# A change to a kernel

A Trainium2 kernel in Tile. Each change is traced through the code before it is run; then its result is given, and at the end why.

## The inputs

From the reference program:

~~~python
D_MODEL = 1024
BATCH = 1
SEQ = 512
DEPTH = 1
GRID_W = 64
CTX_LEN = 256
NA_HEAD_DIM = 64
N_NA_HEADS = (D_MODEL // 2) // NA_HEAD_DIM
NA_WIDTH = N_NA_HEADS * NA_HEAD_DIM
NA_WIN_H = 8
NA_WIN_W = 16
NA_QBLOCK_W = 16
NA_KSPAN_W = NA_QBLOCK_W + NA_WIN_W
ROPE_BASE = 10000.0
HG_DK = 128
HG_DV = 128
N_HG_HEADS = (D_MODEL // 2) // HG_DV
HG_KEY_WIDTH = N_HG_HEADS * HG_DK
HG_WIDTH = N_HG_HEADS * HG_DV
HG_CHUNK = 32
MIX_WIDTH = NA_WIDTH + HG_WIDTH
IN_COLS = 3 * NA_WIDTH + 3 * HG_KEY_WIDTH + 2 * HG_WIDTH
N_EXPERTS = 16
EC_CAPACITY_FACTOR = 2
D_EXPERT = ((8 * D_MODEL // 3 + 63) // 64) * 64
RMS_EPS = 1e-6
kernel_name = 'hybrid_na_hgrn2_ec_diffusion_block'
_drawn_inputs = setup_inputs
def setup_inputs(seed: int = 0) -> dict:
    key = jax.random.key(seed)
    ks = jax.random.split(key, 19)
    nrm = jax.random.normal
    d = D_MODEL
    f32 = jnp.float32
    return {
        'x': nrm(ks[0], (BATCH, SEQ, d), f32),
        'c': nrm(ks[1], (BATCH, d), f32),
        'ctx': nrm(ks[2], (BATCH, CTX_LEN, d), f32),
        'c_ctx': nrm(ks[3], (d,), f32),
        'w_mod': 0.5 * d ** -0.5 * nrm(ks[4], (DEPTH, d, 6 * d), f32),
        'b_mod': 0.01 * nrm(ks[5], (DEPTH, 6 * d), f32),
        'g_pre1': 1.0 + 0.05 * nrm(ks[6], (DEPTH, d), f32),
        'g_post1': 1.0 + 0.05 * nrm(ks[7], (DEPTH, d), f32),
        'g_pre2': 1.0 + 0.05 * nrm(ks[8], (DEPTH, d), f32),
        'g_post2': 1.0 + 0.05 * nrm(ks[9], (DEPTH, d), f32),
        'w_in': d ** -0.5 * nrm(ks[10], (DEPTH, d, IN_COLS), f32),
        'w_out': MIX_WIDTH ** -0.5 * nrm(ks[11], (DEPTH, MIX_WIDTH, d), f32),
        'na_rpb': 0.1 * nrm(ks[12], (DEPTH, N_NA_HEADS, 2 * NA_WIN_H - 1, 2 * NA_WIN_W - 1), f32),
        'hg_lb_logits': 0.5 * nrm(ks[13], (DEPTH + 1, HG_KEY_WIDTH), f32),
        'hg_norm': 1.0 + 0.05 * nrm(ks[14], (DEPTH, HG_DV), f32),
        'w_router': d ** -0.5 * nrm(ks[15], (DEPTH, d, N_EXPERTS), f32),
        'w_gate': d ** -0.5 * nrm(ks[16], (DEPTH, N_EXPERTS, d, D_EXPERT), f32),
        'w_up': d ** -0.5 * nrm(ks[17], (DEPTH, N_EXPERTS, d, D_EXPERT), f32),
        'w_down': D_EXPERT ** -0.5 * nrm(ks[18], (DEPTH, N_EXPERTS, D_EXPERT, d), f32),
    }
def setup_inputs(seed=0):
    import zlib
    import numpy as np
    out = dict(_drawn_inputs(seed))
    spreads = {}
    factors = {'g_post2': 3.807, 'na_rpb': 3.149}
    for name, (base, spread) in spreads.items():
        noise = np.random.default_rng([zlib.crc32(name.encode()), seed]).standard_normal(out[name].shape)
        drawn = base * np.exp(spread * noise) if base else spread * noise
        out[name] = jnp.asarray(drawn.astype(out[name].dtype))
    for name, factor in factors.items():
        out[name] = (out[name] * factor).astype(out[name].dtype)
    return out
~~~

## The kernel

This version passes the check below. Parts that the changes do not touch are left out, as marked.

~~~python
from contextlib import ExitStack
import numpy as np
import concourse.bass as bass
import concourse.tile as tile
from concourse import mybir
from concourse._compat import with_exitstack
F32 = mybir.dt.float32
F32R = mybir.dt.float32r
U32 = mybir.dt.uint32
I32 = mybir.dt.int32
AF = mybir.ActivationFunctionType
OP = mybir.AluOpType
PSUM = bass.MemoryType.PSUM
D = 1024
KT = D // 128
SEQ = 512
CTX = 256
NT = SEQ + CTX
GW = 64
NCB = 4
HG = 4
CH = 32
NE = 16
CAP = 64
DE = 2752
EPS = 1e-6
BIG = 1e30
COLS = {"qn": 0, "kn": 512, "vn": 1024, "qh": 1536, "zf": 2048, "zb": 2560, "ih": 3072, "gh": 3584}
C_ID = 0
C_IOTA = 128
C_RC = C_IOTA + 64
C_RS = C_RC + 512
C_WIN = C_RS + 512
C_MF = C_WIN + 96
C_MB = C_MF + 128
C_XF = C_MB + 128
C_XB = C_XF + 192
NCONST = C_XB + 192
N_SMALL = 48
# ... lines 40 to 46 left out
    pos = np.where((dd < 32)[:, None], (t // GW)[None, :], (t % GW)[None, :]).astype(np.float32)
# ... lines 48 to 52 left out
    for v, (j, c0) in enumerate(((0, 0), (1, 8), (3, 32))):
# ... lines 54 to 60 left out
    same = s // CH == k // CH
# ... lines 62 to 72 left out
def earlier():
    p = np.arange(128)
    r, q = (p // 16)[:, None], p[:, None]
    rt, qt = (p // 16)[None, :], p[None, :]
    m = [rt <= r] * 3 + [qt < q] + [rt < r] * 3
    return np.stack(m, axis=1).astype(np.float32)
def token_order():
    p = np.arange(128)
    return np.concatenate([(p // 16) * GW + 16 * j + p % 16 for j in range(4)])
@with_exitstack
def moe_block(ctx: ExitStack, tc: tile.TileContext, I, out, dbg=None):
    nc = tc.nc
    dbg = dbg or {}
    V, S, G, T = nc.vector, nc.scalar, nc.gpsimd, nc.tensor
    def pool(name, bufs=1, side=None, space=None):
        kw = {"reuse_waits": "tile"}
        if side:
            kw["side"] = side
        if space:
            kw["space"] = space
        cm = tc.tile_pool(name=name, bufs=bufs, **kw)
        return cm, cm.__enter__()
    def close(cm):
        cm.__exit__(None, None, None)
    dram = tc.dram_tile
    NSLOT = 18
    heap_cm, heap = pool("heap", side="left")
    def big(shape, name, dt=F32):
        return heap.tile(list(shape), dt, name=name, tag="h8", bufs=NSLOT)
    ps = ctx.enter_context(tc.tile_pool(name="ps", bufs=1, space=PSUM))
    def pst(shape, tag, bufs):
        return ps.tile(list(shape), F32, name=tag, tag=tag, bufs=bufs)
    def mmt(shape=(128, 512)):
        return pst(shape, "mm", 2)
    def aux(shape=(128, 512)):
        return pst(shape, "aux", 4)
    def otl(shape=(128, 512)):
        return pst(shape, "o", 2)
    side, side2 = [], []
    def tick(n=1, of=side):
        for _ in range(n):
            while of:
                try:
                    next(of[0])
                    break
                except StopIteration:
                    of.pop(0)
    def slot(n=3):
        tick(n)
        tick(1, side2)
    def drain():
        while side2:
            tick(1, side2)
        while side:
            tick()
    cst_cm, cst = pool("cst", side="left")
    cc = cst.tile([128, C_RC], F32, name="cc")
    small = cst.tile([128, N_SMALL], F32, name="small")
    nc.sync.dma_start(small, I["small"])
    nc.sync.dma_start(cc, I["consts"][:, 0:C_RC])
    ident = cc[:, C_ID:C_ID + 128]
    pm05 = cst.tile([128, 8], F32, name="pm05")
    G.memset(pm05, -0.5)
    sc32 = cst.tile([128, KT, 32], F32, name="sc32")
    G.memset(sc32, 0.0)
    zero1 = cst.tile([128, 1], F32, name="zero1")
    G.memset(zero1, 0.0)
    zero = zero1.to_broadcast([128, 256])
    one1 = cst.tile([128, 1], F32, name="one1")
    G.memset(one1, 1.0)
    one_r = one1.to_broadcast([128, 256])
    rows = big((128, 2, 2, 512), "rows")
    G.memset(rows, 0.0)
    onec = cst.tile([128, 2], F32, name="onec")
    G.memset(onec, 0.0)
    G.memset(onec[0:64, 1:2], 1.0)
    thirty = cst.tile([128, 2], F32, name="thirty")
    G.memset(thirty, D ** 0.5)
    G.memset(thirty[64:128, 0:1], 1.0)
    def rnorm_of(ss0, ss1, rs):
        V.tensor_scalar(rs, ss0, ss1, D * EPS, op0=OP.add, op1=OP.add)
        G.tensor_tensor(rs, rs, pm05[:, 0:1], op=OP.pow)
    def rstd_of(ss, rs, n, of=D):
        V.tensor_scalar(rs, ss, 1.0 / of, EPS, op0=OP.mult, op1=OP.add)
        G.tensor_tensor(rs, rs, pm05[:, 0:n], op=OP.pow)
    e_cm, ep = pool("early", side="right")
    xt = []
    def load_x(i):
        if i % 2 == 0:
            load_x.two = big((128, 2, D), f"x{i}")
        x = load_x.two[:, i % 2]
        src = I["x"][i * 128:(i + 1) * 128, :] if i < 4 else I["ctx"][(i - 4) * 128:(i - 3) * 128, :]
        nc.sync.dma_start(x, src)
        xt.append(x)
# ... lines 167 to 175 left out
    def load(u):
        if u < len(ulist):
            name, half = ulist[u]
            c0 = COLS[name] + 256 * half
            raws[u] = big((128, KT, 256), "wraw")
            nc.sync.dma_start(raws[u], I["w_in"][:, c0:c0 + 256].rearrange("(k p) c -> p k c", p=128))
    def split(u):
        if u < len(ulist):
            raw = raws.pop(u)
            hi = big((128, KT, 256), "whi", F32R)
            lo = big((128, KT, 256), "wlo", F32R)
            S.activation(hi, raw, AF.Copy)
            V.tensor_sub(lo, raw, hi.bitcast(F32))
            wparts[u] = hi, lo
    def begin(u):
        split(u + 1)
        load(u + 2)
        return wparts.pop(u)
    load(0)
    sgc = cst.tile([128, 16], F32, name="sgc")
# ... lines 196 to 198 left out
    ss = cst.tile([128, 6], F32, name="ss")
    rs = cst.tile([128, 6], F32, name="rs")
    junk = ep.tile([128, D], F32, name="junk")
    def norm_x(i):
        S.activation(junk, xt[i], AF.Square, accum_out=ss[:, i:i + 1])
        rstd_of(ss[:, i:i + 1], rs[:, i:i + 1], 1)
        V.tensor_scalar(xt[i], xt[i], rs[:, i:i + 1], None, op0=OP.mult)
    def load_half(b):
        wm = []
        for k in range(KT):
            if k % 2 == 0:
                wm2 = big((128, 2, 2, 512), "wm")
            wm.append(wm2[:, k % 2])
            nc.sync.dma_start(wm[k], I["w_mod"][k * 128:(k + 1) * 128, 0:2048].rearrange(
                "p (n c) -> p n c", n=2)[:, :, 512 * b:512 * b + 512])
        return wm
    def mod_half(pm, wm, k):
        for n in range(4):
            T.matmul(pm[32 * n:32 * n + 32, :], sc32[:, k, :], wm[k][:, n // 2, (n % 2) * 256:(n % 2) * 256 + 256],
                     start=(k == 0), stop=(k == KT - 1), tile_position=(0, 32 * n))
# ... lines 219 to 225 left out
    xT = [ep.tile([128, NT], F32, name=f"xT{k}") for k in range(KT)]
# ... lines 227 to 235 left out
    tab = big((128, NCONST - C_RC), "tab")
    nc.sync.dma_start(tab, I["consts"][:, C_RC:])
    def const(c, n):
        return tab[:, c - C_RC:c - C_RC + n]
    modT = cst.tile([128, 2, 16], F32, name="modT")
    hs = cst.tile([128, 2, 8], F32, name="hs")
    def mod_columns(b, pm):
        m1 = ep.tile([128, 256], F32, name=f"m1{b}")
# ... lines 244 to 248 left out
            def at(a):
                return a.rearrange("p (v b n q) -> p b v q n", v=2, b=2, n=2)[:, b]
# ... lines 251 to 255 left out
    hc = [big((128, 8, 256), f"hc{i}", F32R) for i in range(2)]
    def hT(i, k, t0, t1):
        if t0 < 512:
            return hl[i][k // 4][:, k % 4, t0:t1]
        return hc[i][:, k, t0 - 512:t1 - 512]
    def modulated(s, ks, t0, t1):
        for k in ks:
            x = xT[k][:, t0:t1]
            V.tensor_scalar(x, x, hs[:, s, k:k + 1], modT[:, s, k:k + 1], op0=OP.mult, op1=OP.add)
        for k in ks:
            x = xT[k][:, t0:t1]
            S.activation(hT(0, k, t0, t1), x, AF.Copy)
            V.tensor_sub(hT(1, k, t0, t1), x, hT(0, k, t0, t1).bitcast(F32))
    gate = big((128, 4, HG, 128), "gate")
    p2 = [[mmt((128, 2, 256)) for _ in range(2)], [aux((128, 2, 256)) for _ in range(2)]]
    def w2(u):
        return wparts[u]
    def gates(u, k):
        for n, (wx, hx) in enumerate(((0, 0), (1, 0), (0, 1))):
            for t in range(4):
                T.matmul(p2[u][t // 2][:, t % 2], hT(hx, k, t * 128, t * 128 + 128), w2(u)[wx][:, k, :],
                         start=(k == 0 and n == 0 and t % 2 == 0), stop=(k == KT - 1 and n == 2),
                         skip_group_check=True)
# ... lines 279 to 295 left out
        for t2 in range(2):
# ... lines 297 to 311 left out
    lb = cst.tile([128, HG], F32, name="lb")
    omlb = cst.tile([128, HG], F32, name="omlb")
    lt = cst.tile([128, 4, HG], F32, name="lt")
# ... lines 315 to 321 left out
    V.tensor_scalar(omlb, lb, -1.0, 1.0, op0=OP.mult, op1=OP.add)
    def feat(w, f, t0, t1):
        p = mmt((128, t1 - t0))
        a = slice(f * 128, f * 128 + 128)
        n = 0
        for k in range(KT):
            for wx, hx in ((0, 0), (0, 1), (1, 0)):
                T.matmul(p, w[wx][:, k, a], hT(hx, k, t0, t1), start=(n == 0), stop=(n == 3 * KT - 1))
                n += 1
        return p
    def toks(w, t0, p):
        n = 0
        for k in range(KT):
            for wx, hx in ((0, 0), (0, 1), (1, 0)):
                T.matmul(p, hT(hx, k, t0, t0 + 128), w[wx][:, k, :], start=(n == 0), stop=(n == 3 * KT - 1))
                n += 1
    for i in range(2):
        nc.sync.dma_start(rows[0:97:32, i], I["rows"][i])
    modd = dram([2, 4, 512], F32, name="modd")
    def mod_rest(rows):
        for b in range(2):
            part = big((128, 2048), "part")
# ... lines 344 to 363 left out
    hgn = gp.tile([128, 128], F32, name="hgn")
    nc.sync.dma_start(hgn, I["hg_norm"].to_broadcast([128, 128]))
    mixh = big((128, HG, 4, 128), "mixh")
    side2.append(mod_rest(rows))
    rows = None
    def t2k(name, shape=(128, 512)):
        return gp.tile(list(shape), F32, name=name, tag="t2k", bufs=6)
# ... lines 371 to 375 left out
    at = []
    for d in range(2):
        a = gp.tile([128, 4, 128], F32, name=f"at{d}")
# ... lines 379 to 382 left out
    rst = gp.tile([128, 512], F32, name="rst")
    G.memset(rst, 1.0)
    G.memset(rst[:, 0:512:CH], 0.0)
    def block_order(dst, src):
        return dst.rearrange("p j (r q) -> p r j q", q=16), src.rearrange("p (r j q) -> p r j q", r=8, j=4)
    def chunks(a):
        return a.rearrange("p (n c) -> p n c", c=CH)
    def hgrn_head(h, fks, q, v):
        X = {}
        for d in range(2):
            X[d] = {}
        for d in range(2):
            x, fk = X[d], fks[d]
            x["bb"] = bb = gp.tile([128, NT], F32, name="bb", bufs=2)
# ... lines 397 to 404 left out
        for d in range(2):
# ... lines 406 to 408 left out
            x["kd"] = kd = gp.tile([128, NT], F32, name="kd", bufs=2)
# ... lines 410 to 413 left out
        for d in range(2):
            x, fk = X[d], fks[d]
            ee, kd = x["ee"], x["kd"]
            x["qx"] = qx = gp.tile([128, 4, 224], F32, name="qx", bufs=2)
# ... lines 418 to 421 left out
            e = gp.tile([128, 4, 4], F32, name="e", bufs=2)
            pre = gp.tile([128, 4, 4], F32, name="pre", bufs=2)
            suf = gp.tile([128, 4, 4], F32, name="suf", bufs=2)
            x["dt"] = dt_ = gp.tile([128, 4], F32, name="dt", bufs=2)
# ... lines 426 to 479 left out
        for d in range(2):
# ... lines 481 to 487 left out
            x["kT"] = kT = gp.tile([128, 5, 128], F32, name="kT", bufs=1)
# ... lines 489 to 513 left out
        so = gp.tile([128, 4], F32, name="so", bufs=2)
        ro = gp.tile([128, 4], F32, name="ro", bufs=2)
# ... lines 516 to 526 left out
        dst, src = block_order(mixh[:, h], pY)
        V.tensor_copy(dst, src)
        yield
    def hgrn_pair(pr, fk, qs, vs):
        S.preload_act_table_set("natural_log_exp_and_others")
        for f in range(2):
            yield from hgrn_head(2 * pr + f, [fk[0][f], fk[1][f]], qs[f], vs[:, :, f * 128:(f + 1) * 128])
    for pr in range(2):
# ... lines 535 to 537 left out
        for f in range(2):
            q = gp.tile([128, 4, 128], F32, name="q", bufs=4)
# ... lines 540 to 546 left out
        for t2 in range(3):
# ... lines 548 to 553 left out
        for d in range(2):
            w = begin(u)
            u += 1
            for f in range(2):
                k_ = gp.tile([128, NT], F32, name="fk", bufs=4)
# ... lines 559 to 570 left out
    rc = const(C_RC, 512)
    rsn = const(C_RS, 512)
    swap = [(i + 16) % 32 for i in range(32)]
    def rope(src, tile2):
        t1 = tile2("rp1")
        t2 = tile2("rp2")
        V.stream_shuffle(t2, src, mask=swap)
        V.tensor_mul(t1, src, rc)
        G.tensor_mul(t2, t2, rsn)
        return t1, t2
    krot = big((128, 4, 512), "krot")
    kvc = big((128, 2, 4, 256), "kvc")
    kctx = kvc[:, 0]
# ... lines 584 to 601 left out
        for t2 in range(3):
# ... lines 603 to 617 left out
    close(g_cm)
    k_cm, keep = pool("keep", side="right")
    bef = keep.tile([128, 7, 128], F32, name="bef")
    nc.sync.dma_start(bef, I["bef"])
    before = [bef[:, 3 - j:7 - j].rearrange("p b c -> p (b c)") for j in range(4)]
    n_cm, np_ = pool("na", side="right")
    ve = big((128, 4, 512), "ve")
    vo = big((128, 3, 512), "vo")
# ... lines 626 to 628 left out
    def wout(k2):
        raw = big((128, 2, D), "woraw")
        nc.sync.dma_start(raw, I["w_out"][k2 * 256:(k2 + 1) * 256, :].rearrange("(k p) c -> p k c", p=128))
        hi = big((128, 2, D), "wohi", F32R)
        lo = big((128, 2, D), "wolo", F32R)
        S.activation(hi, raw, AF.Copy)
        V.tensor_sub(lo, raw, hi.bitcast(F32))
        return hi, lo
    def outproj(p, lhs, w, n):
        m = 0
        for wx, lx in ((0, 0), (1, 0), (0, 1)):
            for k in range(4):
                T.matmul(p, lhs[lx][:, k], w[k // 2][wx][:, k % 2, n * 512:(n + 1) * 512],
                         start=(m == 0), stop=(m == 11))
                m += 1
    qpl = big((128, 4, 4, 128), "qpl")
    qrot = big((128, 4, 4, 128), "qrot")
    def n2k(name):
        return np_.tile([128, 512], F32, name=name, tag="s", bufs=5)
    for half in range(2):
        w = begin(u)
        u += 1
        for f in range(2):
            hp = 2 * half + f
            p = feat(w, f, 0, 512)
            qs_ = n2k("qsc")
            S.activation(qs_, p, AF.Copy, scale=-0.125)
            t1, t2 = rope(qs_, n2k)
            dst, a1 = block_order(qrot[:, hp], t1)
            _, a2 = block_order(qrot[:, hp], t2)
            for j in range(4):
                G.tensor_add(dst[:, :, j], a1[:, :, j], a2[:, :, j])
            dst, a1 = block_order(qpl[:, hp], qs_)
            S.activation(dst, a1, AF.Copy)
    rpb = np_.tile([128, 8, 272], F32, name="rpb")
    nc.sync.dma_start(rpb, I["rpb"])
    wr = np_.tile([128, KT, NE], F32, name="wr")
    nc.sync.dma_start(wr, I["w_router"].rearrange("(k p) e -> p k e", p=128))
    mhi = big((128, HG, 4, 128), "mhi", F32R)
    mlo = big((128, HG, 4, 128), "mlo", F32R)
    S.activation(mhi, mixh, AF.Copy)
    V.tensor_sub(mlo, mixh, mhi.bitcast(F32))
    mixh = None
    res2 = [big((128, 2, D), f"res{i}") for i in range(2)]
    res = [res2[j // 2][:, j % 2] for j in range(4)]
    def out_state(mhi, mlo):
        wo = [wout(2), wout(3)]
        for j in range(4):
            for n in range(2):
                p = mmt()
                outproj(p, (mhi[:, :, j], mlo[:, :, j]), wo, n)
                S.activation(res[j][:, n * 512:(n + 1) * 512], p, AF.Copy)
                yield
    side.append(out_state(mhi, mlo))
    mhi = mlo = None
    affs = cst.tile([128, 4, NE], F32, name="affs")
    vt = [[ve[:, 0], ve[:, 1]], [vo[:, 0], vo[:, 1]], [vo[:, 1], vo[:, 2]], [ve[:, 2], ve[:, 3]]]
    pos = {}
    biases = [np_.tile([128, 512], F32, name=f"bias{i}") for i in range(2)]
    for b in biases:
        G.memset(b[:, 256:512], 0.0)
    def att_a(j, h):
        c0 = (0, 8, 24, 32)[j]
        off = (16, 8, 8, 0)[j]
        var = (0, 1, 1, 2)[j]
        win = const(C_WIN + 32 * var, 32)
        hp, pa = h // 2, slice(64 * (h % 2), 64 * (h % 2) + 64)
        bias = biases[h % 2]
        G.tensor_sub(bias[:, 0:256].rearrange("p (b r c) -> p r b c", b=4, r=8),
                     win[:, None, :].to_broadcast([128, 8, 32]).rearrange("p r (b c) -> p r b c", c=8),
                     rpb[:, h, off:off + 256].rearrange("p (r b c) -> p r b c", r=8, b=4))
        p = aux()
        kw = krot[pa, hp].rearrange("p (r b c) -> p b r c", r=8, b=8)[:, c0 // 8:c0 // 8 + 4]
        T.matmul(p[:, 0:256], qrot[pa, hp, j], kw, start=True, stop=True)
        T.matmul(p[:, 256:512], qpl[pa, hp, j], kctx[pa, hp], start=True, stop=True)
        s = n2k("s")
        mn = np_.tile([128, 4], F32, name="mn", bufs=4)
        V.tensor_tensor_reduce(out=s, in0=p, in1=bias, op0=OP.add, op1=OP.min, scale=1.0, scalar=3e38,
                               accum_out=mn[:, 1:2])
        S.activation(s, s, AF.Exp, scale=-1.0, bias=mn[:, 1:2], accum_out=mn[:, 2:3])
        return s, mn
    def att_n(s, mn):
        V.reciprocal(mn[:, 3:4], mn[:, 2:3])
        V.tensor_scalar(s, s, mn[:, 3:4], None, op0=OP.mult)
    def att_b(s):
        pT = aux((128, 4, 128))
        for i in range(4):
            T.transpose(pT[:, i], s[:, i * 128:(i + 1) * 128], ident)
        sT = np_.tile([128, 4, 128], F32, name="sT", bufs=3)
        S.activation(sT, pT, AF.Copy)
        return sT
    def att_c(j, h, sT):
        if h == 0:
            pos[j] = otl((128, 4, 128))
        hp, pa = h // 2, slice(64 * (h % 2), 64 * (h % 2) + 64)
        for i in range(4):
            vv = vt[j][i] if i < 2 else vc[:, i - 2]
            T.matmul(pos[j][pa, hp], vv[:, h * 64:(h + 1) * 64], sT[:, i], start=(i == 0), stop=(i == 3))
    wo_na = []
    gs = [big((128, 2, D), f"gs{i}") for i in range(2)]
    g1, sh2, s2 = gs[0][:, 0], gs[0][:, 1], gs[1][:, 0]
    def gain(t, v):
        src = modd.rearrange("b (v h) c -> (b v) (h c)", v=2)[v:v + 1]
        nc.sync.dma_start(t, src.to_broadcast([128, D]))
    for t, v in ((g1, 0), (sh2, 1), (s2, 2)):
        gain(t, v)
    cr = cst.tile([128, NE], F32, name="cr")
    shT = np_.tile([128, KT, 128], F32, name="hT2", bufs=1)
    def shift_logits():
        for k4 in range(2):
            pT = aux((128, 4, 128))
            for i in range(4):
                T.transpose(pT[:, i], sh2[:, (4 * k4 + i) * 128:(4 * k4 + i + 1) * 128], ident)
            V.tensor_copy(shT[:, 4 * k4:4 * k4 + 4], pT)
        yield
        pr_ = aux((128, NE))
        for k in range(KT):
            T.matmul(pr_, shT[:, k], wr[:, k], start=(k == 0), stop=(k == KT - 1))
        V.tensor_copy(cr, pr_)
        yield
# ... lines 749 to 751 left out
    def project(j, hp):
        if hp == 0:
            if not wo_na:
                wo_na.extend([wout(0), wout(1)])
            early[j] = ([np_.tile([128, 4, 128], F32R, name=nm, bufs=1) for nm in ("nhi", "nlo")], [mmt(), mmt()])
        (nhi, nlo), p = early[j]
        S.activation(nhi[:, hp], pos[j][:, hp], AF.Copy)
        V.tensor_sub(nlo[:, hp], pos[j][:, hp], nhi[:, hp].bitcast(F32))
        for n in range(2):
            for m, (wx, a) in enumerate(((0, nhi), (1, nhi), (0, nlo))):
                T.matmul(p[n], a[:, hp], wo_na[hp // 2][wx][:, hp % 2, n * 512:(n + 1) * 512],
                         start=(hp == 0 and m == 0), stop=(hp == 3 and m == 2))
    def finish(j):
        if j not in early:
            nhi = np_.tile([128, 4, 128], F32R, name="nhi", bufs=1)
            nlo = np_.tile([128, 4, 128], F32R, name="nlo", bufs=1)
            S.activation(nhi, pos[j], AF.Copy)
            V.tensor_sub(nlo, pos[j], nhi.bitcast(F32))
        xr = np_.tile([128, D], F32, name="xr", bufs=1)
        nc.gpsimd.dma_start(xr, I["xb"][j * 128:(j + 1) * 128, :])
# ... lines 772 to 774 left out
        m = np_.tile([128, D], F32, name="m", bufs=1)
        mg = np_.tile([128, D], F32, name="mg", bufs=1)
        sj = np_.tile([128, 8], F32, name="sj", bufs=2)
        junk = np_.tile([128, 512], F32, name="junk2", bufs=1)
        for n in range(2):
# ... lines 780 to 785 left out
            V.tensor_add(m[:, c], p, res[j][:, c])
            S.activation(junk, m[:, c], AF.Square, accum_out=sj[:, n:n + 1])
            V.tensor_mul(mg[:, c], m[:, c], g1[:, c])
            yield
        rnorm_of(sj[:, 0:1], sj[:, 1:2], sj[:, 2:3])
        yield
        x1 = res[j]
        xs2 = h2[j]
        for n in range(2):
            c = slice(n * 512, (n + 1) * 512)
            V.scalar_tensor_tensor(x1[:, c], mg[:, c], sj[:, 2:3], xr[:, c], op0=OP.mult, op1=OP.add)
            S.activation(junk, x1[:, c], AF.Square, accum_out=sj[:, 3 + n:4 + n])
            V.tensor_mul(xs2[:, c], x1[:, c], s2[:, c])
            if n:
# ... lines 800 to 803 left out
        hT2 = np_.tile([128, KT, 128], F32, name="hT2", bufs=1)
        for k4 in range(2):
# ... lines 806 to 810 left out
        pr_ = aux((128, NE))
        for k in range(KT):
            T.matmul(pr_, hT2[:, k], wr[:, k], start=(k == 0), stop=(k == KT - 1))
        sm = np_.tile([128, 4], F32, name="sm", bufs=2)
        V.scalar_tensor_tensor(affs[:, j], pr_, sj[:, 5:6], cr, op0=OP.mult, op1=OP.add)
        V.tensor_reduce(sm[:, 1:2], affs[:, j], axis=mybir.AxisListType.X, op=OP.max, negate=True)
        S.activation(affs[:, j], affs[:, j], AF.Exp, bias=sm[:, 1:2], accum_out=sm[:, 2:3])
# ... lines 818 to 820 left out
        for n in range(2):
            c = slice(n * 512, (n + 1) * 512)
            V.scalar_tensor_tensor(xs2[:, c], xs2[:, c], sj[:, 5:6], sh2[:, c], op0=OP.mult, op1=OP.add)
        if "h2" in dbg:
            nc.gpsimd.dma_start(dbg["h2"][j * 128:(j + 1) * 128], xs2)
    side.append(shift_logits())
    def ranks(e, row, rk, rows, c0, c1, part):
        n = c1 - c0
        for j in rows:
            a = affs[:, j, e:e + 1]
            junk = keep.tile([128, 512], F32, name="cmp", bufs=1)
            V.tensor_scalar(junk[:, 0:n], row[:, c0:c1], a, 0.0, op0=OP.is_gt, op1=OP.add,
                            accum_out=rk[:, j, part:part + 1])
            V.scalar_tensor_tensor(junk[:, 0:n], row[:, c0:c1], a, before[j][:, c0:c1], op0=OP.is_equal, op1=OP.mult,
                                   accum_out=rk[:, j, part + 1:part + 2])
    def spread(e, row, j0, j1):
        pr_ = aux((128, (j1 - j0) * 128))
        for j in range(j0, j1):
            T.transpose(pr_[:, (j - j0) * 128:(j - j0 + 1) * 128], affs[:, j, e:e + 1].to_broadcast([128, 128]), ident)
        S.activation(row[:, j0 * 128:j1 * 128], pr_, AF.Copy)
    first = {}
    def ranks_first(part):
        if part == 0:
            first["row"] = keep.tile([128, 512], F32, name="row", bufs=1)
            first["rk"] = keep.tile([128, 4, 4], F32, name="rk4")
            G.memset(first["rk"], 0.0)
            spread(0, first["row"], 0, 3)
        else:
            ranks(0, first["row"], first["rk"], range(3), 0, 384, 0)
        yield
    units = [(j, h) for j in range(4) for h in range(8)]
    A, B = {}, {}
    LB, LC = 3, 4
    for n in range(len(units) + LC):
        if n < len(units):
            A[n] = att_a(*units[n])
        if 0 <= n - 1 < len(units):
            att_n(*A[n - 1])
        if 0 <= n - LB < len(units):
            B[n - LB] = att_b(A.pop(n - LB)[0])
        if n - LC >= 0:
            j, h = units[n - LC]
            att_c(j, h, B.pop(n - LC))
            if j in [3] and h in (5, 7):
                for hp in range(0 if h == 5 else h // 2, h // 2 + 1):
                    project(j, hp)
            if h == 7:
                side.append(finish(j))
                if j > 1:
                    side.append(ranks_first(j - 2))
        tick()
    drain()
    if "aff" in dbg:
        nc.gpsimd.dma_start(dbg["aff"].rearrange("(t p) e -> p t e", p=128), affs)
    close(n_cm)
    tab = None
    g1 = sh2 = s2 = gs = None
    ctx.enter_context(tc.manual_schedule())
    m_cm, mp = pool("moe", side="right")
    acc = []
    iota = cc[:, C_IOTA:C_IOTA + CAP]
    def one_hot(hot, rk, i):
        rt = mp.tile([128, 4], F32, name="rt", bufs=2)
        V.tensor_reduce(rt, rk, axis=mybir.AxisListType.X, op=OP.add)
        V.tensor_tensor(hot[:, :, i], iota[:, None, :].to_broadcast([128, 4, CAP]),
                        rt[:, :, None].to_broadcast([128, 4, CAP]), op=OP.is_equal)
    def select(e0, out):
        hot = mp.tile([128, 4, 2, CAP], F32, name="hot", bufs=2)
        xT = mp.tile([128, KT, 2, CAP], F32, name="xT", bufs=2)
        back = mp.tile([128, 512], F32R, name="back", bufs=2)
        gt = mp.tile([128, 2], F32, name="gt", bufs=2)
        out.append((xT, back, gt))
        def gather():
            for k4 in range(2):
                pX = aux((128, 4, 2, CAP))
                for k in range(4):
                    for j in range(4):
                        T.matmul(pX[:, k], h2[j][:, (4 * k4 + k) * 128:(4 * k4 + k + 1) * 128], hot[:, j],
                                 start=(j == 0), stop=(j == 3))
                S.activation(xT[:, 4 * k4:4 * k4 + 4], pX, AF.Copy)
                yield
        def gather_one(i):
            pG = aux()
            for j in range(4):
                for g in range(2):
                    T.matmul(pG[64 * g:64 * g + 64], hot[:, j, i], h2[j][:, g * 512:(g + 1) * 512],
                             start=(j == 0), stop=(j == 3))
            xg = keep.tile([128, 512], F32, name="cmp", bufs=1)
            S.activation(xg, pG, AF.Copy)
            pX = aux((128, 4, 2, CAP))
            for k in range(4):
                T.transpose(pX[:, k].rearrange("p g c -> p (g c)"), xg[:, k * 128:(k + 1) * 128], ident)
            V.tensor_copy(xT[:, 0:4, i], pX[:, :, 0])
            S.activation(xT[:, 4:8, i], pX[:, :, 1], AF.Copy)
        for i in range(2):
            e = e0 + i
            if e == 0:
                row, rk = first["row"], first["rk"]
                spread(e, row, 3, 4)
                ranks(e, row, rk, range(3), 384, 512, 2)
                ranks(e, row, rk, [3], 0, 512, 0)
            else:
                row = keep.tile([128, 512], F32, name="row", bufs=1)
                rk = mp.tile([128, 4, 2], F32, name="rk", bufs=2)
                spread(e, row, 0, 4)
                ranks(e, row, rk, range(4), 0, 512, 0)
            one_hot(hot, rk, i)
            yield
            if e0 == 0:
                gather_one(i)
# ... lines 931 to 941 left out
        if e0 + 2 == NE:
            hot2 = mp.tile([128, 4, 2, CAP], F32, name="hot", bufs=2)
            for i in range(2):
                G.tensor_copy(hot2[:, :, i], hot[:, :, 1])
            back2 = mp.tile([128, 512], F32R, name="back2")
            gt2 = mp.tile([128, 1], F32, name="gt2")
# ... lines 948 to 958 left out
    def expert(e, xT, y, i):
        xe = [xT[:, k, i] for k in range(KT)]
        hid = mp.tile([128, 22, CAP], F32, name="hidT", bufs=1)
        def turn(c, n, sl):
            f0 = c // 128
            pT = aux((128, 4, CAP))
            for f in range((n + 127) // 128):
                m = min(128, n - f * 128)
                T.transpose(pT[0:m, f], sl[:, f * 128:f * 128 + m], ident[0:64, 0:64])
            nf = n // 128
            V.tensor_copy(hid[:, f0:f0 + nf], pT[:, 0:nf])
            if n % 128:
                V.tensor_copy(hid[0:n % 128, f0 + nf], pT[0:n % 128, nf])
        late = None
        for c, n in cuts:
            ws = []
            for nm in ("w_gate", "w_up"):
                src = I[nm][e].rearrange("(k p) f -> p k f", p=128)
                t = []
                for k4 in range(2):
                    if (c, nm, k4) in ((1536, "w_up", 0), (1536, "w_up", 1), (2048, "w_gate", 0)):
                        w = mp.tile([128, 4, 512], F32, name="wx", bufs=3)
# ... lines 981 to 992 left out
            sl = mp.tile([64, 512], F32, name="sl", bufs=2)
            S.activation(sl[:, 0:n], p[0:64, 0:n], AF.Silu)
            V.tensor_mul(sl[:, 0:n], sl[:, 0:n], p[64:128, 0:n])
            late = c, n, sl
            tick()
        src = I["w_down"][e]
# ... lines 999 to 1019 left out
        for g in range(2):
            S.activation(y[i * CAP:(i + 1) * CAP, g * 512:(g + 1) * 512], pd[64 * g:64 * g + 64], AF.Copy)
    def down_last(src, hid, late, turn):
        for n in range(2):
            pd = otl()
# ... lines 1025 to 1038 left out
            yield pd
    def parts(dst, src, gate_):
        S.activation(dst[0], src, AF.Copy, scale=gate_)
        V.scalar_tensor_tensor(dst[1], src, gate_, dst[0].bitcast(F32), op0=OP.mult, op1=OP.subtract)
    def add_rows(j, n, back, yn):
        p = mmt()
        for i in range(2):
            T.matmul(p, back[:, j * 128:(j + 1) * 128], yn[i], start=(i == 0), stop=(i == 1))
        return acc[j][:, n * 512:(n + 1) * 512], p
    def scatter(e0, back, gt, y, r=slice(0, 2 * CAP)):
        if not acc:
            acc2 = [big((128, 2, D), f"acc{i}") for i in range(2)]
# ... lines 1051 to 1068 left out
    for _ in range(2):
        next(s0)
    side.append(s0)
    for e0 in range(0, NE, 2):
        xT, back, gt = sel.pop(0)
        y = big((128, D), "y")
        for _ in expert(e0, xT, y, 0):
# ... lines 1076 to 1084 left out
    xT2, back2, gt2 = sel.pop(0)
    g2 = big((128, 2, D), "g2")[:, 0]
    gain(g2, 3)
    sums = mp.tile([128, 4, 4], F32, name="sums")
# ... lines 1089 to 1091 left out
    for n, pd in enumerate(expert(NE - 1, xT, None, 1)):
# ... lines 1093 to 1096 left out
        def total(j, n):
            a, p = add_rows(j, n, back2, [yl[:, 0, n], yl[:, 1, n]])
            V.tensor_add(a, a, p)
            S.activation(o[j][:, n * 512:(n + 1) * 512], a, AF.Square, accum_out=sums[:, j, n:n + 1])
            if n:
                rnorm_of(sums[:, j, 0:1], sums[:, j, 1:2], sums[:, j, 2:3])
            c = slice(n * 512, (n + 1) * 512)
            G.tensor_mul(a, a, g2[:, c])
        def first():
            for j in range(4):
                total(j, 0)
                yield
        if n == 0:
            side.append(first())
    def close_block(j):
        for n in range(2):
            c = slice(n * 512, (n + 1) * 512)
            V.scalar_tensor_tensor(o[j][:, c], acc[j][:, c], sums[:, j, 2:3], res[j][:, c], op0=OP.mult, op1=OP.add)
        nc.sync.dma_start(out[j * 128:(j + 1) * 128], o[j])
# ... lines 1116 to 1123 left out
    close(heap_cm)
def layout(x, c, ctx, c_ctx, w_mod, b_mod, g_pre1, g_post1, g_pre2, g_post2, w_in, w_out, na_rpb,
           hg_lb_logits, hg_norm, w_router, w_gate, w_up, w_down):
    x, ctx = np.asarray(x), np.asarray(ctx)
# ... lines 1128 to 1134 left out
    rows = np.stack([bm, gm]).transpose(0, 2, 1, 3)
# ... lines 1136 to 1146 left out
def kernel(**inputs):
# ... lines 1148 to 1151 left out
    for name, a in layout(**inputs).items():
        a = np.ascontiguousarray(a)
        arrays[f"in_{name}_dram"] = a
        aps[name] = nc.dram_tensor(f"in_{name}_dram", a.shape, mybir.dt.from_np(a.dtype), kind="ExternalInput").ap()
    out = nc.dram_tensor("out_0_dram", (SEQ, D), F32, kind="ExternalOutput").ap()
# ... lines 1157 to 1160 left out
    full = np.empty_like(got)
    full[token_order()] = got
    return full.reshape(1, SEQ, D)
~~~

## The check

Each version is built for the chip and then run in the instruction-level simulator with its race detector on. The run must end, and the outputs must be finite and agree with the reference within bounds. A version can fail by a data race, a semaphore race, a deadlock, NaN or inf, wrong values, a read of memory that it has not written, or a refusal by the build. The simulator fills memory that was never written with NaN and refuses most reads of bytes that still belong to an earlier tile. Tile gives a tile its slot at its first write; tiles of one tag take their slots in the order in which the code first writes them, while other ready work may be reordered; a deadlock over slots is found when the kernel is built.

## Change 1, to the kernel above

~~~diff
--- before.py
+++ after.py
@@ -6,6 +6,7 @@
 from concourse._compat import with_exitstack
 F32 = mybir.dt.float32
 F32R = mybir.dt.float32r
+BF16 = mybir.dt.bfloat16
 U32 = mybir.dt.uint32
 I32 = mybir.dt.int32
 AF = mybir.ActivationFunctionType
@@ -28,10 +29,10 @@
 COLS = {"qn": 0, "kn": 512, "vn": 1024, "qh": 1536, "zf": 2048, "zb": 2560, "ih": 3072, "gh": 3584}
 C_ID = 0
 C_IOTA = 128
-C_RC = C_IOTA + 64
+C_WIN = C_IOTA + 64
+C_RC = C_WIN + 96
 C_RS = C_RC + 512
-C_WIN = C_RS + 512
-C_MF = C_WIN + 96
+C_MF = C_RS + 512
 C_MB = C_MF + 128
 C_XF = C_MB + 128
 C_XB = C_XF + 192
@@ -617,8 +618,8 @@
     gate = None
     close(g_cm)
     k_cm, keep = pool("keep", side="right")
-    bef = keep.tile([128, 7, 128], F32, name="bef")
-    nc.sync.dma_start(bef, I["bef"])
+    bef = keep.tile([128, 7, 128], BF16, name="bef")
+    nc.gpsimd.dma_start(bef, I["bef"])
     before = [bef[:, 3 - j:7 - j].rearrange("p b c -> p (b c)") for j in range(4)]
     n_cm, np_ = pool("na", side="right")
     ve = big((128, 4, 512), "ve")
@@ -631,8 +632,10 @@
         nc.sync.dma_start(raw, I["w_out"][k2 * 256:(k2 + 1) * 256, :].rearrange("(k p) c -> p k c", p=128))
         hi = big((128, 2, D), "wohi", F32R)
         lo = big((128, 2, D), "wolo", F32R)
-        S.activation(hi, raw, AF.Copy)
-        V.tensor_sub(lo, raw, hi.bitcast(F32))
+        for i in range(8):
+            k, c = i // 4, slice(256 * (i % 4), 256 * (i % 4) + 256)
+            S.activation(hi[:, k, c], raw[:, k, c], AF.Copy)
+            V.tensor_sub(lo[:, k, c], raw[:, k, c], hi[:, k, c].bitcast(F32))
         return hi, lo
     def outproj(p, lhs, w, n):
         m = 0
@@ -641,10 +644,9 @@
                 T.matmul(p, lhs[lx][:, k], w[k // 2][wx][:, k % 2, n * 512:(n + 1) * 512],
                          start=(m == 0), stop=(m == 11))
                 m += 1
-    qpl = big((128, 4, 4, 128), "qpl")
-    qrot = big((128, 4, 4, 128), "qrot")
+    qb = [big((128, 4, 2, 2, 128), f"qb{i}") for i in range(2)]
     def n2k(name):
-        return np_.tile([128, 512], F32, name=name, tag="s", bufs=5)
+        return np_.tile([128, 512], F32, name=name, tag="s", bufs=4)
     for half in range(2):
         w = begin(u)
         u += 1
@@ -654,20 +656,23 @@
             qs_ = n2k("qsc")
             S.activation(qs_, p, AF.Copy, scale=-0.125)
             t1, t2 = rope(qs_, n2k)
-            dst, a1 = block_order(qrot[:, hp], t1)
-            _, a2 = block_order(qrot[:, hp], t2)
+            a1, a2, a3 = (a.rearrange("p (r j q) -> p r j q", r=8, j=4) for a in (t1, t2, qs_))
             for j in range(4):
-                G.tensor_add(dst[:, :, j], a1[:, :, j], a2[:, :, j])
-            dst, a1 = block_order(qpl[:, hp], qs_)
-            S.activation(dst, a1, AF.Copy)
+                dst = qb[j // 2][:, hp, 0, j % 2].rearrange("p (r q) -> p r q", q=16)
+                G.tensor_add(dst, a1[:, :, j], a2[:, :, j])
+            for i in range(2):
+                dst = qb[i][:, hp, 1].rearrange("p j (r q) -> p r j q", q=16)
+                S.activation(dst, a3[:, :, 2 * i:2 * i + 2], AF.Copy)
+    tab = rc = rsn = None
     rpb = np_.tile([128, 8, 272], F32, name="rpb")
     nc.sync.dma_start(rpb, I["rpb"])
     wr = np_.tile([128, KT, NE], F32, name="wr")
     nc.sync.dma_start(wr, I["w_router"].rearrange("(k p) e -> p k e", p=128))
     mhi = big((128, HG, 4, 128), "mhi", F32R)
     mlo = big((128, HG, 4, 128), "mlo", F32R)
-    S.activation(mhi, mixh, AF.Copy)
-    V.tensor_sub(mlo, mixh, mhi.bitcast(F32))
+    for h in range(HG):
+        S.activation(mhi[:, h], mixh[:, h], AF.Copy)
+        V.tensor_sub(mlo[:, h], mixh[:, h], mhi[:, h].bitcast(F32))
     mixh = None
     res2 = [big((128, 2, D), f"res{i}") for i in range(2)]
     res = [res2[j // 2][:, j % 2] for j in range(4)]
@@ -691,7 +696,7 @@
         c0 = (0, 8, 24, 32)[j]
         off = (16, 8, 8, 0)[j]
         var = (0, 1, 1, 2)[j]
-        win = const(C_WIN + 32 * var, 32)
+        win = cc[:, C_WIN + 32 * var:C_WIN + 32 * var + 32]
         hp, pa = h // 2, slice(64 * (h % 2), 64 * (h % 2) + 64)
         bias = biases[h % 2]
         G.tensor_sub(bias[:, 0:256].rearrange("p (b r c) -> p r b c", b=4, r=8),
@@ -699,8 +704,8 @@
                      rpb[:, h, off:off + 256].rearrange("p (r b c) -> p r b c", r=8, b=4))
         p = aux()
         kw = krot[pa, hp].rearrange("p (r b c) -> p b r c", r=8, b=8)[:, c0 // 8:c0 // 8 + 4]
-        T.matmul(p[:, 0:256], qrot[pa, hp, j], kw, start=True, stop=True)
-        T.matmul(p[:, 256:512], qpl[pa, hp, j], kctx[pa, hp], start=True, stop=True)
+        T.matmul(p[:, 0:256], qb[j // 2][pa, hp, 0, j % 2], kw, start=True, stop=True)
+        T.matmul(p[:, 256:512], qb[j // 2][pa, hp, 1, j % 2], kctx[pa, hp], start=True, stop=True)
         s = n2k("s")
         mn = np_.tile([128, 4], F32, name="mn", bufs=4)
         V.tensor_tensor_reduce(out=s, in0=p, in1=bias, op0=OP.add, op1=OP.min, scale=1.0, scalar=3e38,
@@ -714,16 +719,17 @@
         pT = aux((128, 4, 128))
         for i in range(4):
             T.transpose(pT[:, i], s[:, i * 128:(i + 1) * 128], ident)
-        sT = np_.tile([128, 4, 128], F32, name="sT", bufs=3)
+        sT = np_.tile([128, 4, 128], F32, name="sT", bufs=4)
         S.activation(sT, pT, AF.Copy)
         return sT
-    def att_c(j, h, sT):
-        if h == 0:
+    def att_c(j, hp, sT):
+        if hp == 0:
             pos[j] = otl((128, 4, 128))
-        hp, pa = h // 2, slice(64 * (h % 2), 64 * (h % 2) + 64)
         for i in range(4):
             vv = vt[j][i] if i < 2 else vc[:, i - 2]
-            T.matmul(pos[j][pa, hp], vv[:, h * 64:(h + 1) * 64], sT[:, i], start=(i == 0), stop=(i == 3))
+            for g in range(2):
+                T.matmul(pos[j][64 * g:64 * g + 64, hp], vv[:, hp * 128 + g * 64:hp * 128 + g * 64 + 64], sT[g][:, i],
+                         start=(i == 0), stop=(i == 3))
     wo_na = []
     gs = [big((128, 2, D), f"gs{i}") for i in range(2)]
     g1, sh2, s2 = gs[0][:, 0], gs[0][:, 1], gs[1][:, 0]
@@ -767,13 +773,18 @@
             nlo = np_.tile([128, 4, 128], F32R, name="nlo", bufs=1)
             S.activation(nhi, pos[j], AF.Copy)
             V.tensor_sub(nlo, pos[j], nhi.bitcast(F32))
-        xr = np_.tile([128, D], F32, name="xr", bufs=1)
-        nc.gpsimd.dma_start(xr, I["xb"][j * 128:(j + 1) * 128, :])
+        src = I["xb"][j * 128:(j + 1) * 128, :]
+        if j < 3:
+            nc.gpsimd.dma_start(gs[1][:, 1], src)
+            xr = [gs[1][:, 1, n * 512:(n + 1) * 512] for n in range(2)]
+        else:
+            xr = [n2k("xr") for _ in range(2)]
+            for n in range(2):
+                nc.gpsimd.dma_start(xr[n], src[:, n * 512:(n + 1) * 512])
         if not wo_na:
             wo_na.extend([wout(0), wout(1)])
         yield
-        m = np_.tile([128, D], F32, name="m", bufs=1)
-        mg = np_.tile([128, D], F32, name="mg", bufs=1)
+        mg = m = res[j]
         sj = np_.tile([128, 8], F32, name="sj", bufs=2)
         junk = np_.tile([128, 512], F32, name="junk2", bufs=1)
         for n in range(2):
@@ -785,15 +796,17 @@
                 outproj(p, (nhi, nlo), wo_na, n)
             V.tensor_add(m[:, c], p, res[j][:, c])
             S.activation(junk, m[:, c], AF.Square, accum_out=sj[:, n:n + 1])
+            yield
+        for n in range(2):
+            c = slice(n * 512, (n + 1) * 512)
             V.tensor_mul(mg[:, c], m[:, c], g1[:, c])
-            yield
         rnorm_of(sj[:, 0:1], sj[:, 1:2], sj[:, 2:3])
         yield
         x1 = res[j]
         xs2 = h2[j]
         for n in range(2):
             c = slice(n * 512, (n + 1) * 512)
-            V.scalar_tensor_tensor(x1[:, c], mg[:, c], sj[:, 2:3], xr[:, c], op0=OP.mult, op1=OP.add)
+            V.scalar_tensor_tensor(x1[:, c], mg[:, c], sj[:, 2:3], xr[n], op0=OP.mult, op1=OP.add)
             S.activation(junk, x1[:, c], AF.Square, accum_out=sj[:, 3 + n:4 + n])
             V.tensor_mul(xs2[:, c], x1[:, c], s2[:, c])
             if n:
@@ -811,6 +824,12 @@
         pr_ = aux((128, NE))
         for k in range(KT):
             T.matmul(pr_, hT2[:, k], wr[:, k], start=(k == 0), stop=(k == KT - 1))
+        if j == 3:
+            yield
+        for n in range(2):
+            c = slice(n * 512, (n + 1) * 512)
+            S.activation(xs2[:, c], xs2[:, c], AF.Copy, scale=sj[:, 5:6])
+            G.tensor_add(xs2[:, c], xs2[:, c], sh2[:, c])
         sm = np_.tile([128, 4], F32, name="sm", bufs=2)
         V.scalar_tensor_tensor(affs[:, j], pr_, sj[:, 5:6], cr, op0=OP.mult, op1=OP.add)
         V.tensor_reduce(sm[:, 1:2], affs[:, j], axis=mybir.AxisListType.X, op=OP.max, negate=True)
@@ -818,75 +837,82 @@
         V.reciprocal(sm[:, 3:4], sm[:, 2:3])
         V.tensor_scalar(affs[:, j], affs[:, j], sm[:, 3:4], None, op0=OP.mult)
         yield
-        for n in range(2):
-            c = slice(n * 512, (n + 1) * 512)
-            V.scalar_tensor_tensor(xs2[:, c], xs2[:, c], sj[:, 5:6], sh2[:, c], op0=OP.mult, op1=OP.add)
         if "h2" in dbg:
             nc.gpsimd.dma_start(dbg["h2"][j * 128:(j + 1) * 128], xs2)
-    side.append(shift_logits())
+    side.insert(0, shift_logits())
     def ranks(e, row, rk, rows, c0, c1, part):
         n = c1 - c0
-        for j in rows:
+        full = keep.tile([128, 512], BF16, name="cmp", bufs=1)
+        for i, j in enumerate(rows):
             a = affs[:, j, e:e + 1]
-            junk = keep.tile([128, 512], F32, name="cmp", bufs=1)
-            V.tensor_scalar(junk[:, 0:n], row[:, c0:c1], a, 0.0, op0=OP.is_gt, op1=OP.add,
+            q = 256 * (i % 2) if n == 128 else 0
+            junk = full[:, q:q + n]
+            V.tensor_scalar(junk, row[:, c0:c1], a, 0.0, op0=OP.is_gt, op1=OP.add,
                             accum_out=rk[:, j, part:part + 1])
-            V.scalar_tensor_tensor(junk[:, 0:n], row[:, c0:c1], a, before[j][:, c0:c1], op0=OP.is_equal, op1=OP.mult,
+            junk = full[:, q + 128:q + 256] if n == 128 else junk
+            V.scalar_tensor_tensor(junk, row[:, c0:c1], a, before[j][:, c0:c1], op0=OP.is_equal, op1=OP.mult,
                                    accum_out=rk[:, j, part + 1:part + 2])
     def spread(e, row, j0, j1):
-        pr_ = aux((128, (j1 - j0) * 128))
         for j in range(j0, j1):
-            T.transpose(pr_[:, (j - j0) * 128:(j - j0 + 1) * 128], affs[:, j, e:e + 1].to_broadcast([128, 128]), ident)
-        S.activation(row[:, j0 * 128:j1 * 128], pr_, AF.Copy)
+            T.transpose(row[:, j * 128:(j + 1) * 128], affs[:, j, e:e + 1].to_broadcast([128, 128]), ident)
     first = {}
     def ranks_first(part):
         if part == 0:
-            first["row"] = keep.tile([128, 512], F32, name="row", bufs=1)
+            first["row"] = otl()
             first["rk"] = keep.tile([128, 4, 4], F32, name="rk4")
-            G.memset(first["rk"], 0.0)
             spread(0, first["row"], 0, 3)
         else:
             ranks(0, first["row"], first["rk"], range(3), 0, 384, 0)
         yield
     units = [(j, h) for j in range(4) for h in range(8)]
     A, B = {}, {}
-    LB, LC = 3, 4
+    LB, LC = 4, 5
     for n in range(len(units) + LC):
         if n < len(units):
             A[n] = att_a(*units[n])
-        if 0 <= n - 1 < len(units):
-            att_n(*A[n - 1])
+        if 0 <= n - 2 < len(units):
+            att_n(*A[n - 2])
         if 0 <= n - LB < len(units):
             B[n - LB] = att_b(A.pop(n - LB)[0])
-        if n - LC >= 0:
+        if n - LC >= 0 and (n - LC) % 2:
             j, h = units[n - LC]
-            att_c(j, h, B.pop(n - LC))
-            if j in [3] and h in (5, 7):
-                for hp in range(0 if h == 5 else h // 2, h // 2 + 1):
-                    project(j, hp)
-            if h == 7:
+            hp = h // 2
+            att_c(j, hp, [B.pop(n - LC - 1), B.pop(n - LC)])
+            if j in [3] and hp > 1:
+                for i in range(0 if hp == 2 else hp, hp + 1):
+                    project(j, i)
+            if hp == 3 and j < 3:
                 side.append(finish(j))
-                if j > 1:
-                    side.append(ranks_first(j - 2))
+                if j == 2:
+                    side += [ranks_first(0), ranks_first(1)]
         tick()
+    ctx.enter_context(tc.manual_schedule())
+    end = finish(3)
+    for c in "eeteeteetteee":
+        if c == "e":
+            next(end, None)
+        else:
+            tick()
     drain()
+    for _ in end:
+        pass
     if "aff" in dbg:
         nc.gpsimd.dma_start(dbg["aff"].rearrange("(t p) e -> p t e", p=128), affs)
     close(n_cm)
-    tab = None
     g1 = sh2 = s2 = gs = None
-    ctx.enter_context(tc.manual_schedule())
     m_cm, mp = pool("moe", side="right")
     acc = []
     iota = cc[:, C_IOTA:C_IOTA + CAP]
-    def one_hot(hot, rk, i):
+    def one_hot(hot, rk, i, j0=0, j1=4):
+        n = j1 - j0
         rt = mp.tile([128, 4], F32, name="rt", bufs=2)
-        V.tensor_reduce(rt, rk, axis=mybir.AxisListType.X, op=OP.add)
-        V.tensor_tensor(hot[:, :, i], iota[:, None, :].to_broadcast([128, 4, CAP]),
-                        rt[:, :, None].to_broadcast([128, 4, CAP]), op=OP.is_equal)
+        V.tensor_reduce(rt[:, 0:n], rk[:, j0:j1], axis=mybir.AxisListType.X, op=OP.add)
+        V.tensor_tensor(hot[:, j0:j1, i], iota[:, None, :].to_broadcast([128, n, CAP]),
+                        rt[:, 0:n, None].to_broadcast([128, n, CAP]), op=OP.is_equal)
     def select(e0, out):
-        hot = mp.tile([128, 4, 2, CAP], F32, name="hot", bufs=2)
-        xT = mp.tile([128, KT, 2, CAP], F32, name="xT", bufs=2)
+        room = big((128, 1536), "room") if e0 else mp.tile([128, 1536], F32, name="room")
+        hot = room[:, 0:512].rearrange("p (j i c) -> p j i c", j=4, i=2)
+        xT = room[:, 512:1536].rearrange("p (k i c) -> p k i c", k=KT, i=2)
         back = mp.tile([128, 512], F32R, name="back", bufs=2)
         gt = mp.tile([128, 2], F32, name="gt", bufs=2)
         out.append((xT, back, gt))
@@ -905,7 +931,7 @@
                 for g in range(2):
                     T.matmul(pG[64 * g:64 * g + 64], hot[:, j, i], h2[j][:, g * 512:(g + 1) * 512],
                              start=(j == 0), stop=(j == 3))
-            xg = keep.tile([128, 512], F32, name="cmp", bufs=1)
+            xg = mp.tile([128, 512], F32, name="sl", bufs=1)
             S.activation(xg, pG, AF.Copy)
             pX = aux((128, 4, 2, CAP))
             for k in range(4):
@@ -917,16 +943,21 @@
             if e == 0:
                 row, rk = first["row"], first["rk"]
                 spread(e, row, 3, 4)
+                ranks(e, row, rk, [3], 0, 384, 0)
                 ranks(e, row, rk, range(3), 384, 512, 2)
-                ranks(e, row, rk, [3], 0, 512, 0)
+                one_hot(hot, rk, i, 0, 3)
+                ranks(e, row, rk, [3], 384, 512, 2)
+                one_hot(hot, rk, i, 3, 4)
             else:
-                row = keep.tile([128, 512], F32, name="row", bufs=1)
+                row = aux()
                 rk = mp.tile([128, 4, 2], F32, name="rk", bufs=2)
                 spread(e, row, 0, 4)
                 ranks(e, row, rk, range(4), 0, 512, 0)
-            one_hot(hot, rk, i)
+                one_hot(hot, rk, i)
             yield
             if e0 == 0:
+                for _ in range(2 * i):
+                    yield
                 gather_one(i)
                 yield
         if e0:
@@ -940,10 +971,10 @@
             T.transpose(pT[:, j * 128:(j + 1) * 128], hot[:, j].rearrange("p i c -> p (i c)"), ident)
         S.activation(back, pT, AF.Copy)
         if e0 + 2 == NE:
-            hot2 = mp.tile([128, 4, 2, CAP], F32, name="hot", bufs=2)
+            hot2 = big((128, 4, 2, CAP), "hot2")
             for i in range(2):
                 G.tensor_copy(hot2[:, :, i], hot[:, :, 1])
-            back2 = mp.tile([128, 512], F32R, name="back2")
+            back2 = big((128, 512), "back2", F32R)
             gt2 = mp.tile([128, 1], F32, name="gt2")
             out.append((xT, back2, gt2))
             yield
@@ -975,8 +1006,14 @@
             for nm in ("w_gate", "w_up"):
                 src = I[nm][e].rearrange("(k p) f -> p k f", p=128)
                 t = []
-                for k4 in range(2):
-                    if (c, nm, k4) in ((1536, "w_up", 0), (1536, "w_up", 1), (2048, "w_gate", 0)):
+                if n < 256:
+                    w = big((128, KT, n), nm) if e else keep.tile([128, KT, n], F32, name="wk", bufs=2)
+                    nc.sync.dma_start(w, src[:, :, c:c + n])
+                    t = [w[:, 0:4], w[:, 4:8]]
+                for k4 in range(2 if n >= 256 else 0):
+                    if c == 0 and nm == "w_gate" and e != 1:
+                        w = keep.tile([128, 4, 512], F32, name="wk", bufs=2)
+                    elif (c, nm, k4) in ((1536, "w_up", 0), (1536, "w_up", 1), (2048, "w_gate", 0)):
                         w = mp.tile([128, 4, 512], F32, name="wx", bufs=3)
                     else:
                         w = big((128, 4, 512), nm)
@@ -990,7 +1027,7 @@
                              start=(k == 0), stop=(k == KT - 1))
             if late:
                 turn(*late)
-            sl = mp.tile([64, 512], F32, name="sl", bufs=2)
+            sl = mp.tile([128, 512], F32, name="sl", bufs=1)[0:64]
             S.activation(sl[:, 0:n], p[0:64, 0:n], AF.Silu)
             V.tensor_mul(sl[:, 0:n], sl[:, 0:n], p[64:128, 0:n])
             late = c, n, sl
~~~

### Trace

1. Hunks in order.
 - BF16 is defined.
 - `C_WIN` moves ahead of `C_RC`. `cc` becomes 288 columns wide and `tab` 1664.
 - `bef` becomes BF16, loaded by a gpsimd DMA.
 - `wout` and the `mhi`/`mlo` splits are done in pieces.
 - `qpl`/`qrot` become `qb[0..1]`. Tag `s` goes 5→4, and `tab = rc = rsn = None` moves earlier.
 - `win` is read from `cc`. `sT` goes 3→4, and `att_c` works per head pair.
 - In `finish`, `xr` lives in `gs[1][:, 1]` or `n2k`, and `mg = m = res[j]`. The final h2 scaling moves to S and G.
 - `ranks` gets BF16 junk. `row` moves to PSUM (`otl`, `aux`), and the `rk4` memset is removed.
 - LB/LC become 4/5. `manual_schedule` is entered earlier, and `finish(3)` is stepped by hand.
 - `select`: `room` holds hot and xT, `xg` moves to tag `sl` in `mp`, and there are `2 * i` extra yields.
 - `hot2`/`back2` move to the heap. Weights use tag `wk` in `keep`.
 - `sl` becomes `[128, 512]` with `bufs=1`.

2. Constants. Each range keeps its own name: C_WIN=192, C_RC=288, C_RS=800, C_MF=1312. `cc` loads columns 0:288, which covers `win` at 192+32*var. `const` subtracts the new C_RC. The body of constants is partly left out, so how it fills the columns is not judged. The printed `const(...)` calls after the new `tab = None` are gone, since `att_a` now uses `cc`.

3. `bef` in BF16: a cast needs the gpsimd queue, by the Trainium skill's DMA page (Cast during DMA, SWDGE only), and the diff uses `nc.gpsimd.dma_start`. Its values are 0/1, so exact. The outputs in `junk` are 0/1 or a product of such, and the accumulators `rk` stay F32. `row` in PSUM is the only PSUM tensor input of each V instruction; `a` and `before` are in SBUF. Legal.

4. Is `rk4` fully written without its memset? Rows 0..2 get parts 0,1 from `ranks_first(1)` and parts 2,3 from `ranks(..., range(3), 384, 512, 2)`. Row 3 gets parts 0,1 from `[3], 0, 384, 0` and 2,3 from `[3], 384, 512, 2`. `one_hot(..., 0, 3)` reads only rows 0..2, and `one_hot(..., 3, 4)` follows row 3's last part. All 16 columns are written before they are read.

5. Tag `s`, four slots with LB=4: `att_a(n)` needs a fifth tile while s(n-4) awaits `att_b(n-4)`, which comes later in the same trip. Is this circular? s(n-4) is released by T transposes. On T they follow only `att_a(n)`'s score matmuls, which write `p`, not `s`. The `pT` slot they need was used by an earlier `aux` tile, whose reader is written earlier. At n=4, s(0) was normalised at n=2. The V write of s(4) therefore waits for T, and T does not wait for it. No cycle.

6. `finish`: `m` overwrites `res[j]` per half, then is squared. `mg` scales it in place only after both squares, and then x1 is written in the same place. Element-wise in-place reads and writes have equal addresses. `xr` as `gs[1][:, 1]` is not a gain column (`g1`, `sh2`, `s2` use the other three). Each of j=0..2 reuses it after its x1 read, which Tile orders. The row at `otl()` comes after pos[3] in tag `o` and takes pos[2]'s slot, whose reader `finish(2)` stands ahead of it in `side`. That closes.

7. Space in the moe phase, bytes per partition:
 - heap 18*8192 = 147456
 - visible cst about 3296
 - keep 1792+1024+64+16384 = 19264
 - mp 6144 (room) + 4096 (back) + 64 + 5632 (hid) + 24576 (wx) + 2048 (sl) + about 224 = 42784

 The total is 212800 against about 212992. It fits by the printed tiles; left-out tiles could alter it, and they are not guessed at.

8. Tag `sl` in `mp` now serves two users with one slot: `sl = mp.tile([128, 512], F32, name="sl", bufs=1)[0:64]` in `expert`, and `xg = mp.tile([128, 512], F32, name="sl", bufs=1)` in `gather_one`. When does `xg` come relative to a live `sl`?
 - In `expert`, a cut ends with `late = c, n, sl` and then `tick()`. That `sl` is still to be read by `turn(*late)`, in the next cut or, for the last one, in the `w_down` loop (`T.transpose(pT[0:m, f], sl[...])`). So across every `tick()` at a cut's end the one slot is occupied by an `sl` whose reader has not been issued.
 - `select(0)` as s0: `for _ in range(2): next(s0)` stops first after `one_hot(hot, rk, 0)`, with `row` and `rk` for e=0, and second after `gather_one(0)`. No expert `sl` exists yet, so that first `xg` is fine.
 - Then `side.append(s0)` and `expert(0, ...)`. Tick 1: ranks for e=1, one_hot, yield. Tick 2: first extra yield of `range(2 * i)` with i=1. Tick 3: second extra yield. Tick 4: `gather_one(1)`.
 - With one visible tick per cut this is the end of the cut with c=1536 (if cuts step by 512). The cuts list is left out, but the code names 0, 1536 and 2048, and `n < 256` implies another, so at least four cuts exist. Extra ticks hidden earlier in a cut would still precede `if late: turn(*late)`, so the conclusion stands for any cut after the first.

9. Following tick 4. `S.activation(xg, pG, AF.Copy)` is the second tile's first write. It must wait until the pending `sl` is released, and that release needs all its accessors, including `turn`'s transposes on T. In `gather_one(1)` the next T work is `T.transpose(pX[:, k]..., xg[...], ident)`, waiting on the S copy. Then come the next cut's gate and up matmuls, and only then `turn(*late)`.

10. Could T run the turn first? `ctx.enter_context(tc.manual_schedule())` is already in force, so the printed order is the issue order. By the Trainium skill's TensorE page, matmuls start and complete in program order and only weight loads are pulled ahead, so a later transpose cannot pass a blocked one. The cycle is: turn's transposes sit behind xg's transposes on T, xg's transposes wait for the S copy, the S copy waits for the `sl` slot, and the slot waits for turn's transposes. In the old code `xg` used tag `cmp` in `keep`, and `sl` had its own two slots, so the tick met no such wait.

11. Remaining places. `row = aux()` for e>0 is read by V only, and its `ranks` finish before the next allocation needs its slot. `ranks` with n=128 uses disjoint quarters of `full`. The `wk` tile of 8*192 floats is 6144 bytes, within the 8192-byte slot. `room` as 1536 floats fits an 8192-byte heap slot. Left-out lines of select, expert and scatter are not judged.

12. Weighing: values, dtypes and initialisation close on printed lines; space is narrow but fits as far as printed. The shared single `sl` slot forms a closed wait during expert 0, on the only issue order the manual schedule allows, and a slot deadlock is found at build. The forecast is a deadlock; the main doubt is that hidden lines of expert or select move `gather_one(1)` past the last `turn`.

Verdict before the run: it deadlocks (chance of passing: 20 in 100).

### Result

The version deadlocked.

~~~text
DeadlockException: Deadlock detected!
Tile sl_4619 (needed by I-4620, InstActivation from kernel.py::935) is waiting for a slot of tag 'sl' (without tag= or offset=, a tile's tag is its name) of pool 'moe' (bufs=1); all of that tag's slots are held by sl_4607.
If the tiles on a line above must be live at the same time, raise bufs= for their tag or give some of them another tag.
  line 1194, in kernel: with tile.TileContext(nc) as tc:
~~~

## Trying a fix

Steps 8 to 10 found it: `sl_4619` is the `xg` that I-4620 writes, and `sl_4607` is the pending cut's `sl`. `xg` needs another slot; a second `sl` slot costs 2048 bytes, far more than step 7 leaves. Tag `back` has two slots of that size, free until `back` is written.

~~~diff
--- before.py
+++ after.py
@@ -932,5 +932,5 @@
                     T.matmul(pG[64 * g:64 * g + 64], hot[:, j, i], h2[j][:, g * 512:(g + 1) * 512],
                              start=(j == 0), stop=(j == 3))
-            xg = mp.tile([128, 512], F32, name="sl", bufs=1)
+            xg = mp.tile([128, 512], F32, name="back", bufs=2)
             S.activation(xg, pG, AF.Copy)
             pX = aux((128, 4, 2, CAP))
~~~

Both `xg` tiles come from `select(0)` before its `back` is first written, and each ends with four transposes issued in the same call, so neither holds a slot against later work. `sl` then has one user, whose `turn` precedes the next write. No bytes are added. The narrow space total and any later slot or race fault behind this early stop remain the risks, so passing is likelier than not. Chance of passing: 72 in 100.

The patched version passed the check.

The run confirms that `xg` in tag `back` ends the deadlock and that the build's space sufficed; the patched version was not run on a chip. The patch cures the fault for the check and takes back no part of the sharing but `xg` in `sl`; `back` may now wait for an `xg`. That `turn` comes in time after an expert's last cut was a guess at left-out lines. No other printed place needs mending.

## Why change 1 failed

The rule, from the code and the message: a tile's first write waits until a slot of its tag is free, and the wait closes on itself when the holder's last reader stands behind work that waits for that write. Here both stand on T, where under `manual_schedule` the order written stands. Before the change `xg` used tag `cmp` of `keep` and `sl` had two slots of its own, so a gather in a tick could not meet the pending `sl`.

On a chip. The build stops while the instructions are being ordered, so no program exists and nothing reaches a chip.

The trace in hindsight. The verdict before the run was right. Step 8 decided it, with steps 9 and 10 closing the cycle: these three hold.

Step 5 looked at another place where a closed wait could have arisen. `A.pop(n - LB)` at trip n is written after `att_a(n)`, and s(n-4) to s(n-1) hold all four slots, so the V write of s(n) does wait for T. No cycle follows, because the transposes of s(n-4) wait for nothing that needs s(n).

Step 11 is not exact on the quarters of `full`: with three rows, `256 * (i % 2)` gives the third row the first row's quarters again. Tile orders these overlapping writes and nothing reads them, so no fault follows.

Step 8's placing of tick 4 rests on the left-out cuts list; step 7's total counts only printed tiles, though the patched version, which by the printed sizes adds no bytes, passed. The first result settles the doubt in step 12 that hidden lines might move `gather_one(1)` past the last `turn`.

To carry over. When a change lets two users share a tag or cuts its slots, check every yield or tick where all of the tag's slots are held by tiles that still have a reader written later. If another first write of that tag can fall there, see whether the reader that would free its slot stands behind work that waits for that write; under a manual schedule the order written decides this.
